# A change to a kernel

A Trainium2 kernel in Tile. Each change is traced through the code before it is run; then its result is given, and at the end why.

## The inputs

From the reference program:

~~~python
D_MODEL = 1024
BATCH = 1
SEQ = 256
DEPTH = 2
CHUNK = 64
HEAD_DIM = 64
N_SELF_HEADS = 12
N_DIFF_HEADS = 6
N_MEM_HEADS = 4
N_MEM = 256
SELF_WIDTH = N_SELF_HEADS * HEAD_DIM
MEM_WIDTH = N_MEM_HEADS * HEAD_DIM
IN_WIDTH = 3 * SELF_WIDTH + MEM_WIDTH
LEFT_CHUNKS = 8
BAND = (LEFT_CHUNKS + 1) * CHUNK
REL_CLIP = 128
N_REL = 2 * REL_CLIP + 1
Q_BLOCK = 128
D_FF = 2816
ROPE_THETA = 10000.0
EPS = 1e-6
NEG_INF = -1e30
N_MIXERS = 2
N_A_LAYERS = (DEPTH + 1) // 2
N_B_LAYERS = DEPTH // 2
DEPTH_2 = 1
N_MIXERS_2 = 3
N_LAYERS_A = len(range(0, DEPTH_2, N_MIXERS_2))
N_LAYERS_B = len(range(1, DEPTH_2, N_MIXERS_2))
N_LAYERS_C = len(range(2, DEPTH_2, N_MIXERS_2))
DEEPNORM_ALPHA = (2.0 * DEPTH_2) ** 0.25
DEEPNORM_BETA = (8.0 * DEPTH_2) ** -0.25
LN_EPS = 1e-5
A_HEADS = 8
A_HEAD_DIM = D_MODEL // A_HEADS
MOBA_BLOCK = 256
MOBA_TOPK = 3
MOBA_Q_CHUNK = 16
REL_BUCKETS = 32
REL_MAX_DIST = 128
B_GROUPS = 8
B_WIDTH = 2 * D_MODEL
B_CHUNK = 128
C_HEADS = 4
C_CHUNK = 64
def setup_inputs(seed=0):
    out = dict(first_inputs(seed))
    for name, value in second_inputs(seed + 1).items():
        if name != "x":
            out[name + "_2"] = value
    return out
def setup_inputs(seed=0):
    import zlib
    import numpy as np
    out = dict(_drawn_inputs(seed))
    spreads = {}
    factors = {'mem_norm': 6.696,
     'mem_q_norm': 8.0,
     'mem_k_norm': 8.0,
     'a_q_norm': 4.641,
     'a_k_norm': 6.18,
     'b_q_norm': 2.953,
     'b_k_norm': 2.827,
     'b_lambda_k1': 2.8,
     'b_lambda_k2': 2.752,
     'b_subln': 3.146,
     'moe_b_router_2': 2.833,
     'moe_b_gate_up_2': 8.0,
     'moe_b_down_2': 8.0}
    for name, (base, spread) in spreads.items():
        noise = np.random.default_rng([zlib.crc32(name.encode()), seed]).standard_normal(out[name].shape)
        drawn = base * np.exp(spread * noise) if base else spread * noise
        out[name] = __import__('jax').numpy.asarray(drawn.astype(out[name].dtype))
    for name, factor in factors.items():
        out[name] = (out[name] * factor).astype(out[name].dtype)
    return out
~~~

## The kernel

This version passes the check below. Parts that the changes do not touch are left out, as marked.

~~~python
import math
from contextlib import ExitStack
import numpy as np
import concourse.bass as bass
import concourse.tile as tile
from concourse import mybir
from concourse.masks import make_identity
F32 = mybir.dt.float32
F32R = mybir.dt.float32r
BF16 = mybir.dt.bfloat16
I32 = mybir.dt.int32
U32 = mybir.dt.uint32
AF = mybir.ActivationFunctionType
ALU = mybir.AluOpType
AX = mybir.AxisListType
PSUM = bass.MemoryType.PSUM
P = 128
D = 1024
KD = D // P
T = 256
NT = T // P
FF = 2816
FG = 256
NFG = FF // FG
RING = 4
RINGS = {"early": 4, "more": 1, "xt": 2, "merge": 2, "ring": RING, "parts": 6, "moe": 2}
NE = 32
LEAD = 2
EG = 2
GATHERED = 4
SLOTS = 64
AWAY = 1000.0
ROOT = (256.0 / 3) ** 2
ALPHA = 2.0 ** 0.25
BEGIN = ("t00 x00 x01 x02 x03 t01 x04 x05 x06 x07 w00 w01 w02 w03 r0 w10 t10 x10 x11 x12 x13 "
         "w11 t11 x14 x15 x16 x17 w12 w13 r1")
ORDER = (
# ... lines 38 to 42 left out
class Net:
    def __init__(self, tc, a):
        self.tc, self.nc, self.a = tc, tc.nc, a
        self.uid = 0
    def setup(self, ctx):
        nc, a = self.nc, self.a
        pool = lambda name, bufs, **kw: ctx.enter_context(self.tc.tile_pool(name=name, bufs=bufs, **kw))
# ... lines 50 to 55 left out
        self.smalls = pool("smalls", 8)
# ... lines 57 to 59 left out
        self.ps_tr = pool("ps_tr", 2, space=PSUM)
# ... lines 61 to 70 left out
    def pool(self, name, bufs, **kw):
        return self.tc.tile_pool(name=self.nm(name), bufs=bufs, reuse_waits="tile", **kw)
    def one(self, shape, name, dt=F32):
        return self.t(self.const, shape, dt, name)
    def mix_consts(self):
        nc, a = self.nc, self.a
        self.hgains = self.one([P, 6], "hgains")
        nc.sync.dma_start(self.hgains, a["h_gain"])
        for i in (0, 1, 4):
            g = self.hgain(i)
            nc.vector.tensor_scalar_mul(g, g, 0.125)
        self.sgain = self.one([P, 1], "sgain")
        nc.sync.dma_start(self.sgain, a["sub_gain"])
        nc.vector.tensor_scalar_mul(self.sgain, self.sgain, 1.0 - (0.8 - 0.6 * math.exp(-0.3)))
    def nm(self, base):
        self.uid += 1
        return f"{base}_{self.uid}"
    def t(self, pool, shape, dt, tag, bufs=None):
        kw = {} if bufs is None else {"bufs": bufs}
        return pool.tile(shape, dt, tag=tag, name=self.nm(tag), **kw)
    def scr(self, cols=512):
        return self.t(self.scratch, [P, 512], F32, "s")[:, :cols]
    def small(self, cols=1, dt=F32):
        return self.t(self.smalls, [P, cols], dt, f"c{cols}", bufs=8)
    def dgain(self, i):
        return self.dgains[:, i * KD:(i + 1) * KD]
    def hgain(self, i):
        return self.hgains[:, i:i + 1]
    def pair(self, pool):
        both = self.t(pool, [P, 2, KD, P], F32R, "w")
        return both[:, 0], both[:, 1]
    def load(self, src, pieces=1):
        raw = self.t(self.ring, [P, 2048], F32, "w")
        n = 2048 // pieces
        for i in range(pieces):
            self.nc.sync.dma_start(raw[:, i * n:(i + 1) * n], src[:, i * n:(i + 1) * n])
        return raw
    def split_steps(self, raw, pool=None):
        pool = pool or self.parts
        hi = self.t(pool, [P, 2048], F32R, "hi")
        lo = self.t(pool, [P, 2048], F32R, "lo")
        shared = self.shared
        def piece(i):
            s = slice(i * 512, (i + 1) * 512)
            self.nc.scalar.activation(hi[:, s], raw[:, s], AF.Copy)
            engine = self.nc.gpsimd if shared and i == 2 else self.nc.vector
            engine.tensor_tensor(lo[:, s], raw[:, s], hi[:, s].bitcast(F32), op=ALU.subtract)
        return (hi, lo), [lambda i=i: piece(i) for i in range(4)]
    def split(self, raw, pool=None):
        parts, steps = self.split_steps(raw, pool)
        for step in steps:
            step()
        return parts
    def unit(self, src, pool=None):
        return self.split(self.load(src), pool)
    def mm3(self, out, lh, ll, rh, rl, start, stop):
        mm = self.nc.tensor.matmul
        mm(out, lh, rh, start=start, stop=False)
        mm(out, lh, rl, start=False, stop=False)
        mm(out, ll, rh, start=False, stop=stop)
    def half_product(self, ps, xT, w, half, js=range(4)):
        hi, lo = xT
        wh, wl = w
        for j in js:
            s = slice(j * 512, (j + 1) * 512)
            self.mm3(ps, hi[:, j], lo[:, j], wh[:, s], wl[:, s], half == j == 0, half == 1 and j == 3)
    def project(self, xT, units):
        ps = self.t(self.ps_mm, [P, 512], F32, "mm")
        for half in range(2):
            self.half_product(ps, [z[:, 4 * half:4 * half + 4] for z in xT], units[half], half)
        return ps
    def rsqrt_steps(self, v, cols=1, tag=None):
        nc = self.nc
        y = self.small(cols) if tag is None else self.t(self.smalls, [P, cols], F32, tag)
        t = self.small(cols)
        def square():
            if cols == 1:
                return [lambda: nc.vector.scalar_tensor_tensor(t, y, v, y, op0=ALU.mult, op1=ALU.mult)]
            return [lambda: nc.vector.tensor_mul(t, y, v), lambda: nc.vector.tensor_mul(t, t, y)]
        step = lambda out, a, c, b, op: lambda: nc.vector.scalar_tensor_tensor(out, a, c, b, op0=op, op1=ALU.mult)
        return y, [lambda: nc.vector.tensor_scalar(y.bitcast(I32), v.bitcast(I32), -0.5, float(0x5F3759DF - (1 << 31)),
                                                   op0=ALU.mult, op1=ALU.add),
                   *square(), step(y, t, 3.0, y, ALU.subtract),
                   *square(), step(t, t, 40.0 / 3, t, ALU.subtract), step(y, t, 80.0, y, ALU.add)]
    def rsqrt(self, v, cols=1, tag=None):
        y, steps = self.rsqrt_steps(v, cols, tag)
        for step in steps:
            step()
        return y
    def rstd(self, x, eps):
        nc = self.nc
        ss = self.small()
        v = self.small()
        junk = self.t(self.scratch, [P, D], BF16, "s")
        nc.scalar.activation(junk, x, AF.Square, accum_out=ss)
        nc.vector.tensor_scalar(v, ss, ROOT / D, ROOT * eps, op0=ALU.mult, op1=ALU.add)
        return self.rsqrt(v, 1, "rs")
    def parts_of(self, ps, hi, lo, gain):
        nc = self.nc
        if gain is None:
            nc.scalar.activation(hi, ps, AF.Copy)
            nc.vector.tensor_sub(lo, ps, hi.bitcast(F32))
            return
        for j in range(ps.shape[1]):
            nc.scalar.activation(hi[:, j], ps[:, j], AF.Copy, scale=gain[:, j:j + 1])
        for j in range(ps.shape[1]):
            nc.vector.scalar_tensor_tensor(lo[:, j], ps[:, j], gain[:, j:j + 1], hi[:, j].bitcast(F32),
                                           op0=ALU.mult, op1=ALU.subtract)
    def transposed(self, src, hi, lo, gain=None):
        for h in range(2):
            self.transposed_half(src, hi, lo, gain, h)
    def transposed_half(self, src, hi, lo, gain, h):
        ps = self.t(self.ps_tr, [P, 4, P], F32, "tr")
        for j in range(4):
            k = 4 * h + j
            self.nc.tensor.transpose(ps[:, j], src[:, k * P:(k + 1) * P], self.ident)
        sl = slice(4 * h, 4 * h + 4)
        self.parts_of(ps, hi[:, sl], lo[:, sl], None if gain is None else gain[:, sl])
# ... lines 189 to 192 left out
        def turn(t, h):
            ps[t, h] = self.t(self.ps_tr, [P, 4, P], F32, "tr")
            for j in range(4):
                k = 4 * h + j
                nc.tensor.transpose(ps[t, h][:, j], self.x[t][:, k * P:(k + 1) * P], self.ident)
        def chunk(t, k):
            hi, lo = (z[:, k] for z in xT[t])
            src, g = ps[t, k // 4][:, k % 4], gain[:, k:k + 1]
            nc.scalar.activation(hi, src, AF.Copy, scale=g)
            nc.vector.scalar_tensor_tensor(lo, src, g, hi.bitcast(F32), op0=ALU.mult, op1=ALU.subtract)
        def rstd(t):
            rs[t] = self.rstd(self.x[t], 1e-6)
# ... lines 205 to 213 left out
    def enter(self, t, gain):
        hi, lo = self.pair(self.xt)
        self.transposed(self.x[t], hi, lo, gain)
        return (hi, lo), None if gain is None else self.rstd(self.x[t], 1e-6)
    def ffn(self, ins, gu, dn, then, hooks={}):
        with self.pool("ffp", 4) as self.ffp, self.pool("dparts", 2) as self.dparts:
            return self.ffn_body(ins, gu, dn, then, hooks)
    def ffn_body(self, ins, gu, dn, then, hooks):
        nc = self.nc
        acc = [[self.t(self.ps_acc, [P, 512], F32, f"acc{t}{h}") for h in range(2)] for t in range(NT)]
        guw, dnw, act, actT = {}, {}, {}, {}
        def gate_up(g, t):
            xT, rs = ins[t]
            ps = self.project(xT, guw[g])
            si, av = self.scr(FG), self.scr(FG)
            nc.scalar.activation(si, ps[:, :FG], AF.Silu, scale=rs)
            nc.vector.scalar_tensor_tensor(av, ps[:, FG:], rs, si, op0=ALU.mult, op1=ALU.mult)
            act[g, t] = av
        def turn(g, t, pool=None):
            ps = self.t(self.ps_tr, [P, 4, P], F32, "tr")
            for j in range(2):
                nc.tensor.transpose(ps[:, j], act[g, t][:, j * P:(j + 1) * P], self.ident)
            if pool is None:
                hi, lo = (self.t(self.ffp, [P, 2, P], F32R, "a" + p) for p in "hl")
            else:
                both = self.t(pool, [P, 2, 2, P], F32R, "s")
                hi, lo = both[:, 0], both[:, 1]
            self.parts_of(ps[:, :2], hi, lo, None)
            actT[g, t] = hi, lo
        def down(g, t):
            hi, lo = actT[g, t]
            wh, wl = dnw[g]
            for h in range(2):
                for j in range(2):
                    s = slice(j * D + h * 512, j * D + (h + 1) * 512)
                    self.mm3(acc[t][h], hi[:, j], lo[:, j], wh[:, s], wl[:, s],
                             g == 0 and j == 0, g == NFG - 1 and j == 1)
        def leave(t):
            for h in range(2):
                xs = self.x[t][:, h * 512:(h + 1) * 512]
                nc.vector.scalar_tensor_tensor(xs, acc[t][h], 0.5, xs, op0=ALU.mult, op1=ALU.add)
# ... lines 255 to 283 left out
        def second():
            down(last, 1)
            leave(1)
            return then(1)
        return [first, second]
    def head_norm(self, raw, heads, dh, eps=1e-6, pool=False):
        nc = self.nc
        sq = self.scr(heads * dh).rearrange("p (h d) -> p h d", h=heads)
        nc.gpsimd.tensor_tensor(sq, raw, raw, op=ALU.mult)
        v = self.small(heads)
        nc.vector.tensor_reduce(v, sq, axis=AX.X, op=ALU.add)
        nc.vector.tensor_scalar(v, v, ROOT / dh, ROOT * eps, op0=ALU.mult, op1=ALU.add)
        r = self.rsqrt(v, heads)
        engine = nc.gpsimd if pool else nc.vector
        engine.tensor_tensor(raw, raw, r.unsqueeze(2).to_broadcast([P, heads, dh]), op=ALU.mult)
    def turn_heads(self, raw, n, outs):
        nc = self.nc
        ps = self.t(self.ps_tr, [P, 4, P], F32, "tr")
        for j in range(n):
            nc.tensor.transpose(ps[:, j], raw[:, j * P:(j + 1) * P], self.ident)
        for first, count, dest, scale in outs:
            nc.scalar.activation(dest, ps[:, first:first + count], AF.Copy, scale=scale)
    def scores(self, qT, kT, nk, dh):
        nc = self.nc
        sc = [self.t(self.ps_acc, [P, 2, 256], F32, f"acc0{s}") for s in range(2)]
        for p in range(2):
            for s in range(2):
                if dh == 64:
                    q, k = (z[s * 64:(s + 1) * 64, p] for z in (qT, kT))
                else:
                    q, k = qT[:, 2 * p + s], kT[:, 2 * p + s]
                nc.tensor.matmul(sc[s][:, p, :nk], q, k, start=True, stop=True)
        return sc
# ... lines 317 to 343 left out
    def turn_blocks(self, blocks, dest, vector):
        nc = self.nc
        ps = self.t(self.ps_tr, [P, 4, P], F32, "tr")
        for i, b in enumerate(blocks):
            nc.tensor.transpose(ps[:, i], b, self.ident)
        src = ps[:, :len(blocks)]
        if len(dest.shape) == 4:
            src = src.rearrange("p (a b) q -> p a b q", a=dest.shape[1])
        if vector:
            nc.vector.tensor_copy(dest, src)
        else:
            nc.scalar.activation(dest, src, AF.Copy)
    def turn_causal(self, e, t, heads, pT):
        for b in range(t + 1):
            self.turn_blocks([e[:, h, b * P:(b + 1) * P] for h in range(heads)], pT[:, :, t + b], b == 0)
    def weigh(self, pT, v, dh, o_hi, o_lo):
        nc = self.nc
        per = P // dh
# ... lines 362 to 372 left out
    def mem_enter(self, l):
        self.mem = []
        for t in range(NT):
            m = self.t(self.ffp, [P, D], F32, "mem", bufs=1)
            self.nc.sync.dma_start(m, self.a["mem"][t * P:(t + 1) * P])
            hi, lo = (self.t(self.ffp, [P, KD, P], F32R, f"mem{p}", bufs=2) for p in "hl")
            self.transposed(m, hi, lo, self.dgain(4 + l))
            self.mem.append(((hi, lo), self.rstd(m, 1e-6)))
# ... lines 381 to 407 left out
    def rope_tables(self):
        nc, a = self.nc, self.a
        S = self.scr
# ... lines 411 to 462 left out
    def merge_into(self, oT, w_out):
        self.oT, self.mps, self.mw, self.mu = oT, {}, w_out, {}
# ... lines 465 to 476 left out
    def mixer(self, l, ins, then):
        with self.pool("mix", 1) as self.mix, self.pool("att", 2) as self.att:
            return self.mixer_body(l, ins, then)
    def mixer_body(self, l, ins, then):
# ... lines 481 to 487 left out
        qT, kT, bias, pT, sums, w, raws, probs, outs = ({} for _ in range(9))
        w_in = a["w_in"][l]
        chunks = {0: 0, "m": 2, 1: 4, 2: 6}
        def dest(c):
            return [z[:, chunks[c]:chunks[c] + 2] for z in oT]
        def pj_mem_v(t):
            if t == 0:
                w["m"] = [self.unit(w_in[3, h]) for h in range(2)]
            xT, rs = ins[t]
            ps = self.project(xT, w["m"])
            raw = raws["m", t] = self.scr(256)
            nc.scalar.activation(raw, ps[:, :256], AF.Copy, scale=rs)
            nc.scalar.activation(v[:, t, :256], ps[:, 256:], AF.Copy, scale=rs)
            self.head_norm(raw.rearrange("p (h d) -> p h d", h=4), 4, 64)
        def pj_v(t):
            if t == 0:
                w["v"] = [self.unit(w_in[4, h]) for h in range(2)]
            xT, rs = ins[t]
            ps = self.project(xT, w["v"])
            nc.scalar.activation(v[:, t, 256:], ps, AF.Copy, scale=rs)
# ... lines 508 to 520 left out
        def turn(c, t):
            sl = slice(t * P, (t + 1) * P)
            if c == "m":
                self.turn_heads(raws[c, t], 2, [(0, 2, qmT[:, :, sl], self.hgain(l))])
                return
            if t == 0:
                qT[c] = self.t(self.mix, [P, 2, T], F32, "qT", bufs=2)
                kT[c] = self.t(self.mix, [P, 2, T], F32, "kT", bufs=2)
            gq, gk = (1.0, 1.0) if diff else (self.hgain(4), self.hgain(5))
            self.turn_heads(raws[c, t], 4, [(0, 2, qT[c][:, :, sl], gq), (2, 2, kT[c][:, :, sl], gk)])
# ... lines 531 to 589 left out
        def turn_out(c):
            ps = self.t(self.ps_tr, [P, 4, P], F32, "tr")
            for i in range(4):
                nc.tensor.transpose(ps[:, 2 * (i % 2) + i // 2], outs[c][:, i * P:(i + 1) * P], self.ident)
            ps = ps.rearrange("p (h t) q -> p h (t q)", t=NT)
            hi, lo = dest(c)
            nc.scalar.activation(hi, ps, AF.Copy, scale=self.sgain)
            nc.vector.scalar_tensor_tensor(lo, ps, self.sgain, hi.bitcast(F32), op0=ALU.mult, op1=ALU.subtract)
        def out_mem():
            ps = self.t(self.ps_acc, [P, 2, 256], F32, f"acc1{self.pv}")
            self.pv = 1 - self.pv
            for p in range(2):
                for s in range(2):
                    for b in range(2):
                        h = 2 * p + s
                        nc.tensor.matmul(ps[64 * s:64 * s + 64, p], self.vm[:, b, h * 64:(h + 1) * 64],
                                         pT["m"][p][:, s, b], start=b == 0, stop=b == 1)
            self.parts_of(ps, *dest("m"), None)
        def product(h, t):
            self.merge(h, t, range(4))
        def chunk(h, t, c):
            self.merge(h, t, (2 * c + 2, 2 * c + 3))
            if c == 2:
                xs = self.x[t][:, h * 512:(h + 1) * 512]
                nc.vector.tensor_add(xs, xs, self.mps[t, h])
        def enter(t):
            left.append(then(0) if t == 0 else lambda: then(1))
        def alone():
            self.shared = False
        left = []
# ... lines 620 to 688 left out
        def turn(c, t):
            g = c // 2
            sl = slice(t * P, (t + 1) * P)
            hs = slice(c % 2 * 2, c % 2 * 2 + 2)
            self.turn_heads(raws[c, t], 4, [(0, 2, qT[g][:, hs, sl], P ** -0.5), (2, 2, kT[g][:, hs, sl], 1.0)])
        def pj_v(c, t):
            if t == 0:
                w["v", c] = [self.unit(a["w_in2"][4 + c, h]) for h in range(2)]
            ps = self.project(ins[t][0], w["v", c])
            nc.scalar.activation(v[:, t, c * 512:(c + 1) * 512], ps, AF.Copy)
        def attend(c, t):
            nk = (t + 1) * P
            sc = self.scores(qT[c][:, :, t * P:(t + 1) * P], kT[c][:, :, :nk], nk, 128)
            probs[c, t], _ = self.softmax(sc, nk, lambda h: bias[c][h // 2][:, h % 2, 256 - nk:])
        def flip(c, t):
            if t == 0:
                pT[c] = self.t(self.att, [P, 4, 3, P], F32, "pT")
            self.turn_causal(probs[c, t], t, 4, pT[c])
        def out(c):
            both = self.t(self.keep, [P, 2, 4, T], F32R, "qk" if c else "oT")
            oT.append([both[:, 0], both[:, 1]])
            self.weigh(pT[c], lambda h, b: v[:, b, c * 512 + h * 128:c * 512 + (h + 1) * 128], 128, *oT[c])
# ... lines 711 to 739 left out
        def late():
            flip(1, 1)
            out(1)
        return late
    def moe_consts(self):
# ... lines 745 to 749 left out
        both = self.scr(2 * KD * NE).rearrange("p (i k n) -> p i k n", i=2, k=KD)
        b_r, rows = self.scr(NE), self.scr(2 * NE).rearrange("p (i n) -> p i n", i=2)
# ... lines 752 to 775 left out
        self.before = self.one([P, P], "before", BF16)
        nc.gpsimd.affine_select(self.before, self.ones, pattern=[[1, P]], compare_op=ALU.is_gt, fill=0.0,
                                base=0, channel_multiplier=-1)
    def land(self):
        nc = self.nc
        x = self.x
        half = [slice(h * 512, (h + 1) * 512) for h in range(2)]
        st = [self.t(self.smalls, [P, 2, 6], F32, "st", bufs=2) for t in range(NT)]
        mv = [self.t(self.smalls, [P, 2], F32, "mv", bufs=2) for t in range(NT)]
        less = [self.t(self.smalls, [P, 1], F32, "less", bufs=2) for t in range(NT)]
        r, steps, lg = {}, {}, {}
        def add(t, h):
            xs = x[t][:, half[h]]
            nc.vector.scalar_tensor_tensor(xs, xs, ALPHA, self.mps[t, h], op0=ALU.mult, op1=ALU.add)
            nc.vector.bn_stats(st[t][:, h], xs)
        def stats(t):
            nc.vector.bn_aggr(mv[t], st[t])
            v = self.small()
            nc.vector.tensor_scalar(v, mv[t][:, 1:2], ROOT, ROOT * 1e-5, op0=ALU.mult, op1=ALU.add)
            nc.vector.tensor_scalar_mul(less[t], mv[t][:, :1], -1.0)
            r[t], steps[t] = self.rsqrt_steps(v, 1, "rs")
        def step(t, n):
            for _ in range(n):
                steps[t].pop(0)()
        def norm(t, h):
            xs = x[t][:, half[h]]
            nc.vector.tensor_scalar(xs, xs, less[t], r[t], op0=ALU.add, op1=ALU.mult)
        def turned(t):
            xT = []
            for h in range(2):
                ps = self.t(self.ps_tr, [P, 4, P], F32, "tr")
                for j in range(4):
                    k = 4 * h + j
                    nc.tensor.transpose(ps[:, j], x[t][:, k * P:(k + 1) * P], self.ident)
                xh = self.scr().rearrange("p (k q) -> p k q", k=4)
                nc.scalar.activation(xh, ps, AF.Copy)
                xT.append(xh)
            return xT
        def product(t, xT):
            lg[t] = ps = self.t(self.ps_acc, [P, 4, P], F32, f"acc1{t}")
            for k in range(KD):
                nc.tensor.matmul(ps[:, 0, :NE], xT[k // 4][:, k % 4], self.w_r[:, k], start=k == 0, stop=k == KD - 1)
        with self.tc.manual_schedule(engines={mybir.EngineType.DVE, mybir.EngineType.Activation}):
# ... lines 819 to 834 left out
            step(1, len(steps[1]))
            route = [self.route(t, lg[t], less[t], r[t]) for t in range(NT)]
            def go(t, n):
                for _ in range(n):
                    next(route[t], None)
# ... lines 840 to 847 left out
            go(0, 1)
            hot = [self.one_hot(0, slice(0, EG))]
            banks = self.gather_banks()
            for k in range(GATHERED):
                if k == 2:
                    go(1, 5)
                self.gather_tile(0, k, hot[0], banks[k // 2][:, k % 2], k % 2 == 0, False)
            hot.append(self.one_hot(1, slice(0, EG)))
        return hot, banks
    def route(self, t, ps, less, r):
        nc = self.nc
        lg = self.one([P, NE], f"logit{t}")
        nc.vector.scalar_tensor_tensor(lg, self.gain_r, less, ps[:, 0, :NE], op0=ALU.mult, op1=ALU.add)
        yield
        nc.vector.scalar_tensor_tensor(lg, lg, r, self.bias_r, op0=ALU.mult, op1=ALU.add)
        yield
        top = self.one([P, 8], f"top{t}")
        ix = self.small(8, U32)
        ixf = self.small(8)
        nc.vector.max(top, lg)
        yield
        nc.vector.max_index(ix, top, lg)
        yield
        nc.vector.tensor_copy(ixf, ix)
        sel = self.small(NE)
        yield
        nc.vector.tensor_scalar(sel, self.ids, ixf[:, 0:1], None, op0=ALU.is_equal)
        for j in range(1, 3):
            yield
            nc.vector.scalar_tensor_tensor(sel, self.ids, ixf[:, j:j + 1], sel, op0=ALU.is_equal, op1=ALU.add)
        ch = self.one([P, NE], f"ch{t}", BF16)
        yield
        nc.vector.scalar_tensor_tensor(ch, self.ids, ixf[:, 3:4], sel, op0=ALU.is_equal, op1=ALU.add)
        self.chosen.append(ch)
        yield
        for u in range(t):
            nc.tensor.matmul(ps[:, 1, :NE], self.ones, self.chosen[u], start=u == 0, stop=False)
        nc.tensor.matmul(ps[:, 1, :NE], self.before, ch, start=t == 0, stop=True)
        pos = self.one([P, NE], f"pos{t}")
# ... lines 887 to 902 left out
    def plan_rest(self):
        nc = self.nc
        ps = self.t(self.ps_tr, [P, 4, P], F32, "tr")
        for t in range(NT):
            nc.tensor.matmul(ps[:, 0, :NE], self.ones, self.chosen[t], start=t == 0, stop=t == NT - 1)
        cnt = self.small(NE)
        nb = self.small(NE)
        nc.vector.tensor_copy(cnt, ps[:, 0, :NE])
        nc.vector.tensor_scalar(nb, cnt, float(SLOTS), None, op0=ALU.is_gt)
        for r in range(2, T // SLOTS):
            nc.vector.scalar_tensor_tensor(nb, cnt, float(r * SLOTS), nb, op0=ALU.is_gt, op1=ALU.add)
        end = self.t(self.moep, [P, NE], F32, "rest_end")
        first = self.t(self.moep, [P, NE], F32, "rest_first")
        nc.vector.tensor_copy(end, nb)
        step = 1
        while step < NE:
            old = self.small(NE)
            nc.vector.tensor_copy(old, end)
            nc.vector.tensor_add(end[:, step:], old[:, step:], old[:, :NE - step])
            step *= 2
        nc.vector.tensor_sub(first, end, nb)
        total = self.t(self.moep, [P, 1], I32, "rest_total")
        nc.vector.tensor_copy(total, end[:, NE - 1:])
        return [total, first, end]
    def rest(self, n, first, end, pick, spare, acc, ln):
        nc, a = self.nc, self.a
        turn = self.t(self.moep, [P, 1], F32, "turn")
        nc.vector.memset(turn, 0.0)
        with self.tc.For_i(0, n, 1):
            here, late = self.small(NE), self.small(NE)
            junk = self.small(NE)
            nc.vector.tensor_scalar(here, end, turn, None, op0=ALU.is_gt)
            nc.vector.tensor_scalar(late, first, turn, None, op0=ALU.is_gt)
            nc.vector.tensor_sub(here, here, late)
            def at(v, start=0.0):
                r = self.small()
                nc.vector.tensor_tensor_reduce(junk, v, here, 1.0, start, ALU.mult, ALU.add, r)
                return r
            ef = at(self.ids)
            ei = self.small(1, I32)
            nc.vector.tensor_copy(ei, ef)
            base = at(first)
            nc.vector.tensor_sub(base, turn, base)
            nc.vector.tensor_scalar(base, base, 1.0, float(SLOTS), op0=ALU.add, op1=ALU.mult)
            nc.vector.tensor_scalar_add(turn, turn, 1.0)
            pos, gate = [], []
            for t in range(NT):
                p = at(self.pos[t])
                nc.vector.tensor_sub(p, p, base)
                pos.append(p)
                gate.append(at(self.gates[t]))
            pk = self.t(self.smalls, [P, 2], F32, "pkr")
            for h in range(2):
                nc.vector.tensor_copy(pk[:, h:h + 1], at(pick[:, :, h]))
            hot = [self.one_hot_of(t, pos[t]) for t in range(NT)]
            xg = self.scr().rearrange("p (k s) -> p k s", k=KD)
            self.gather(hot, xg)
            gT = self.back(self.gated(hot, gate, 1), 1)
            e = nc.sync.value_load(ei[:1, :1], min_val=0, max_val=NE - 1)
            gu, dn = a["w_gu"][bass.ds(e, 1)], a["w_dn"][bass.ds(e, 1)]
            def load(i, src):
                nc.sync.dma_start(spare[i % 2], src)
                return spare[i % 2]
            banks = self.gate_up_banks(pk)
            for k in range(KD):
                self.gate_up(banks[0], xg[:, k], load(k, gu[0, k * P:(k + 1) * P]), k)
            y = self.down(self.turn_act(self.gated_unit(*banks)),
                          lambda i: load(i, dn[0, i * 256:(i + 1) * 256].rearrange("(c p) d -> p c d", c=2)))
            for h in range(2):
                hs = slice(64 * h, 64 * h + 64)
                for t in range(NT):
                    so_far = self.scr()
                    nc.vector.tensor_copy(so_far, acc[t][h])
                    nc.tensor.matmul(acc[t][h], self.ident, so_far, start=True, stop=False)
                    nc.tensor.matmul(acc[t][h], gT[t][hs, 0], y[hs], start=False, stop=True)
            self.finish(acc, ln)
    def bias_rows(self):
        nc = self.nc
        self.brow = rows = self.one([P, 2, 512], "brow", F32R)
        for gu in range(2):
            raw = self.scr()
            nc.gpsimd.dma_start(raw, self.a["b_gu"][:, gu])
            hi = self.t(self.scratch, [P, 512], F32R, "s")
            nc.vector.tensor_copy(hi, raw)
            for h in range(2):
                a, b = slice(64 * h, 64 * h + 32), slice(64 * h + 32, 64 * h + 64)
                nc.vector.tensor_copy(rows[a, gu], raw[a])
                nc.vector.tensor_sub(rows[b, gu], raw[b], hi[b].bitcast(F32))
        self.pick = pick = self.one([P, NE, 2], "pick")
        nc.gpsimd.memset(pick, 0.0)
        for i in range(4):
            s = slice(32 * i, 32 * i + 32)
            nc.gpsimd.tensor_copy(pick[s, :, i // 2], self.ident[s, s])
    def gather_banks(self):
        return [self.t(pool, [P, 2, 256], F32, tag)[:, :, :EG * SLOTS] for pool, tag in
                ((self.ps_acc, "acc00"), (self.ps_acc, "acc01"), (self.ps_tr, "tr"), (self.ps_tr, "tr"))]
    def gather_tile(self, t, k, hot, out, start, stop):
        self.nc.tensor.matmul(out, self.x[t][:, k * P:(k + 1) * P], hot, start=start, stop=stop)
    def gathered(self, k2, ps, xg):
        n = xg.shape[-1]
        for j in range(2):
            k = 2 * k2 + j
            g, b = (self.ln1[:, i:i + 1] for i in (k, KD + k))
            if j:
                self.nc.scalar.activation(xg[:, k], ps[:, j, :n], AF.Identity, scale=g, bias=b)
            else:
                self.nc.vector.tensor_scalar(xg[:, k], ps[:, j, :n], g, b, op0=ALU.mult, op1=ALU.add)
    def gather(self, hot, xg):
        n = xg.shape[-1]
        for k2 in range(KD // 2):
            ps = self.t(self.ps_tr, [P, 2, 256], F32, "tr")
            for j in range(2):
                for t in range(NT):
                    self.gather_tile(t, 2 * k2 + j, hot[t], ps[:, j, :n], t == 0, t == NT - 1)
            self.gathered(k2, ps, xg)
    def one_hot(self, t, es):
        return self.one_hot_of(t, self.pos[t][:, es])
    def one_hot_of(self, t, pos):
        n = pos.shape[-1]
        shape = [P, n, SLOTS]
        oh = self.scr(n * SLOTS)
        self.nc.vector.tensor_tensor(oh.rearrange("p (e s) -> p e s", e=n),
                                     self.slots.unsqueeze(1).to_broadcast(shape),
                                     pos.unsqueeze(2).to_broadcast(shape), op=ALU.is_equal)
        return oh
    def gated(self, hot, gate, n):
        out = []
        for t in range(NT):
            g = self.scr(n * 2 * SLOTS).rearrange("p (e c s) -> p e c s", e=n, c=2)
            for c in range(2):
                self.nc.vector.tensor_mul(g[:, :, c], hot[t].rearrange("p (e s) -> p e s", e=n),
                                          gate[t].unsqueeze(2).to_broadcast([P, n, SLOTS]))
            out.append(g)
        return out
    def back(self, gated, n):
        nc = self.nc
        out = []
        for t in range(NT):
            ps = self.t(self.ps_tr, [P, 4, P], F32, "tr")
            for e in range(n):
                nc.tensor.transpose(ps[:, e], gated[t][:, e].rearrange("p c s -> p (c s)"), self.ident)
            gT = self.t(self.moep, [P, n, P], F32, f"back{t}") if n > 1 else self.scr(P).unsqueeze(1)
            nc.scalar.activation(gT, ps[:, :n], AF.Copy, scale=1.0 / 1.702)
            out.append(gT)
        return out
    def expert_units(self):
        a = self.a
        gu = lambda e, ks: (a["w_gu"][e, k * P:(k + 1) * P] for k in ks)
        yield from gu(0, range(LEAD))
        for e in range(NE):
            yield from gu(e, range(LEAD, KD))
            if e + 1 < NE:
                yield from gu(e + 1, range(LEAD))
            for i in range(4):
                yield a["w_dn"][e, i * 256:(i + 1) * 256].rearrange("(c p) d -> p c d", c=2)
    def fetch(self, src=None):
        i = self.loads % sum(RINGS.values())
        self.loads += 1
        for name, n in RINGS.items():
            if i < n:
                break
            i -= n
        tag = "w" if name != "parts" else ("hi", "lo")[i % 2]
        raw = self.t(self.rings[name], [P, 2048], F32, tag)
        if self.loads == NE * 12:
            for c in range(2):
                self.nc.sync.dma_start(raw[:, c * D:(c + 1) * D], src[:, c])
        elif src is not None:
            self.nc.sync.dma_start(raw, src)
        return raw
    def prefetch(self, name, n=None):
        if name not in self.rings:
            self.rings[name] = self.ctx.enter_context(self.pool(name, RINGS[name], side="right"))
        self.ahead += [self.fetch(next(self.units)) for _ in range(n or RINGS[name])]
    def unit_of_expert(self):
        return self.ahead.pop(0) if self.ahead else self.fetch(next(self.units))
    def gate_up_banks(self, pick):
        nc = self.nc
        ps = [self.t(self.ps_mm, [P, 512], F32, "mm") for _ in range(2)]
        pk = self.t(self.scratch, [P, 512], F32R, "s")[:, :2 * SLOTS].rearrange("p (h s) -> p h s", h=2)
        nc.gpsimd.tensor_copy(pk, pick.unsqueeze(2).to_broadcast([P, 2, SLOTS]))
        return ps, pk.rearrange("p h s -> p (h s)")
    def gate_up(self, ps, xk, w, k):
        for gu in range(2):
            for h in range(2):
                c = gu * D + h * 512
                self.nc.tensor.matmul(ps[gu][64 * h:64 * h + 64], xk, w[:, c:c + 512], start=k == 0, stop=False)
    def gated_unit(self, ps, pk):
        nc = self.nc
        for gu in range(2):
            nc.tensor.matmul(ps[gu], pk, self.brow[:, gu], start=False, stop=True)
        g, u = self.scr(), self.scr()
        nc.vector.tensor_scalar_min(g, ps[0], 7.0)
        nc.scalar.activation(g, g, AF.Silu, scale=1.702)
        nc.vector.tensor_scalar(u, ps[1], 7.0, -7.0, op0=ALU.min, op1=ALU.max)
        nc.vector.scalar_tensor_tensor(u, u, 1.0, g, op0=ALU.add, op1=ALU.mult)
        return u
    def turn_act(self, u):
        nc = self.nc
        pt = self.t(self.ps_tr, [P, 4, P], F32, "tr")
        for j in range(4):
            nc.tensor.transpose(pt[:, j], u[:, j * P:(j + 1) * P], self.ident)
        aT = self.scr().rearrange("p (j s) -> p j s", j=4)
        nc.scalar.activation(aT, pt, AF.Copy)
        return aT
    def down(self, aT, unit):
        nc = self.nc
        py = self.t(self.ps_tr, [P, 512], F32, "tr")
        for i in range(4):
            w = unit(i)
            for c in range(2):
                h, j = i // 2, i % 2 * 2 + c
                for d in range(2):
                    nc.tensor.matmul(py[64 * d:64 * d + 64], aT[:, j, 64 * h:64 * h + 64],
                                     w[:, c * D + d * 512:c * D + d * 512 + 512],
                                     start=i == 0 and c == 0, stop=i == 3 and c == 1)
        y = self.scr()
        nc.vector.tensor_copy(y, py)
        return y
    def moe(self):
        with self.pool("moe", RINGS["moe"]) as self.rings["moe"], self.pool("moep", 1) as self.moep:
            self.moe_body()
    def down_bias(self, acc):
        nc = self.nc
        bd = [self.t(self.scratch, [NE, 512], F32, "s") for h in range(2)]
        for h in range(2):
            nc.gpsimd.dma_start(bd[h], self.a["b_dn"][:, h * 512:(h + 1) * 512])
        for t in range(NT):
            ps = self.t(self.ps_tr, [P, 4, P], F32, "tr")
            nc.tensor.transpose(ps[:NE, 0], self.gates[t], self.ident)
            gT = self.scr(P)[:NE]
            nc.vector.tensor_copy(gT, ps[:NE, 0])
            for h in range(2):
                nc.tensor.matmul(acc[t][h], gT, bd[h], start=False, stop=False)
    def moe_body(self):
        nc, a = self.nc, self.a
        hot, banks = self.land()
        acc = [[None, None], [None, None]]
        group, bank, back = {}, {}, {}
        def start(e):
            bank[e] = self.gate_up_banks(self.pick[:, e])
            if e % EG == 0:
                es = slice(e, e + EG)
                xg = self.t(self.moep, [P, KD, EG * SLOTS], F32, "xg")
                group[e // EG] = xg, [self.one_hot(t, es) for t in range(NT)] if e else hot
                if e:
                    self.gather(group[e // EG][1], xg)
        def product(e, k):
            xg, hot = group[e // EG]
            if e == 0 and k % 2 == 0:
                for j in range(2):
                    for t in range(0 if k >= GATHERED else 1, NT):
                        self.gather_tile(t, k + j, hot[t], banks[k // 2][:, j], t == j == 0, t == j == 1)
                self.gathered(k // 2, banks[k // 2], xg)
            j = e % EG
            self.gate_up(bank[e][0], xg[:, k, j * SLOTS:(j + 1) * SLOTS], self.unit_of_expert(), k)
        def weights(e):
            if e == 0:
                for t in range(NT):
                    self.gate(t)
            es = slice(e, e + EG)
            back[e // EG] = self.back(self.gated(group[e // EG][1], [g[:, es] for g in self.gates], EG), EG)
        def residual(t):
            tiles = []
            for h in range(2):
                ps = self.t(self.ps_tr, [P, 4, P], F32, "tr")
                xT = self.scr().rearrange("p (k q) -> p k q", k=4)
                for j in range(4):
                    k = 4 * h + j
                    nc.tensor.transpose(ps[:, j], self.x[t][:, k * P:(k + 1) * P], self.ident)
                    g, b = (self.ln1_alpha[:, i:i + 1] for i in (k, KD + k))
                    nc.vector.tensor_scalar(xT[:, j], ps[:, j], g, b, op0=ALU.mult, op1=ALU.add)
                tiles.append(xT)
            return tiles
        def add_residual(t, tiles):
            for h in range(2):
                for j in range(4):
                    nc.tensor.matmul(acc[t][h][:, j * P:(j + 1) * P], tiles[h][:, j], self.ident, start=False, stop=False)
        def combine(e, y):
            gT = back[e // EG]
            for t in range(NT):
                for h in range(2):
                    hs = slice(64 * h, 64 * h + 64)
                    if e == 0:
                        acc[t][h] = self.t(self.ps_acc, [P, 512], F32, f"acc{t}{h}")
                    nc.tensor.matmul(acc[t][h], gT[t][hs, e % EG], y[hs], start=e == 0, stop=e == NE - 1)
        start(0)
        for k in range(LEAD):
            product(0, k)
        for e in range(NE):
            for k in range(LEAD, KD):
                product(e, k)
                if e and k == LEAD:
                    combine(e - 1, y)
                    if e == 1:
                        self.down_bias(acc)
                    if e == NE // 2:
                        add_residual(0, residual(0))
                    if e == NE - 1:
                        last = residual(1)
            if e == 2:
                plan = self.plan_rest()
            if e == 5:
                plan[0] = nc.values_load(plan[0][:1, :1], min_val=0, max_val=T * 4 // SLOTS)
            if e == NE - 1:
                break
            u = self.gated_unit(*bank[e])
            if e % EG == 0:
                weights(e)
            start(e + 1)
            product(e + 1, 0)
            aT = self.turn_act(u)
            for k in range(1, LEAD):
                product(e + 1, k)
            y = self.down(aT, lambda i: self.unit_of_expert())
        with self.tc.manual_schedule(engines={mybir.EngineType.PE}):
            u = self.gated_unit(*bank[e])
            add_residual(1, last)
            y = self.down(self.turn_act(u), lambda i: self.unit_of_expert())
        spare = [self.fetch() for _ in range(2)]
        ln = self.fetch(a["ln2"])
        combine(NE - 1, y)
        self.finish(acc, ln)
        self.rest(*plan, self.pick, spare, acc, ln)
    def finish(self, acc, ln):
        nc = self.nc
        less, r, steps, z = {}, {}, {}, {}
        half = [slice(h * 512, (h + 1) * 512) for h in range(2)]
        g, b = ln[:, :D], ln[:, D:]
        def stats(t):
            st = self.t(self.smalls, [P, 2, 6], F32, "st", bufs=2)
            for h in range(2):
                nc.vector.bn_stats(st[:, h], acc[t][h])
            mv = self.t(self.smalls, [P, 2], F32, "mv", bufs=2)
            nc.vector.bn_aggr(mv, st)
            v = self.small()
            less[t] = self.t(self.smalls, [P, 1], F32, "less", bufs=2)
            nc.vector.tensor_scalar(v, mv[:, 1:2], ROOT, ROOT * 1e-5, op0=ALU.mult, op1=ALU.add)
            nc.vector.tensor_scalar_mul(less[t], mv[:, :1], -1.0)
            r[t], steps[t] = self.rsqrt_steps(v)
        def centre(t, h):
            z[t, h] = self.scr()
            if t and h:
                nc.vector.scalar_tensor_tensor(z[t, h], acc[t][h], less[t], g[:, half[h]], op0=ALU.add, op1=ALU.mult)
            else:
                nc.scalar.activation(z[t, h], acc[t][h], AF.Identity, bias=less[t])
                nc.gpsimd.tensor_tensor(z[t, h], z[t, h], g[:, half[h]], op=ALU.mult)
        def scale(t, h):
            nc.vector.scalar_tensor_tensor(z[t, h], z[t, h], r[t], b[:, half[h]], op0=ALU.mult, op1=ALU.add)
            nc.sync.dma_start(self.out[t * P:(t + 1) * P, half[h]], z[t, h])
        with self.tc.manual_schedule(engines={mybir.EngineType.DVE}):
            stats(0)
            centre(0, 0)
            centre(0, 1)
            stats(1)
            centre(1, 0)
            for pair in zip(steps[0], steps[1]):
                for step in pair:
                    step()
            scale(0, 0)
            centre(1, 1)
            scale(0, 1)
            scale(1, 0)
            scale(1, 1)
def halves(w):
    K, N = w.shape
    return w.reshape(K // 512, 4, P, N // 512, 512).transpose(3, 0, 2, 1, 4).reshape(N // 512, K // 512, P, 2048)
def gate_up_units(g, u):
    both = np.stack([g.reshape(D, NFG, FG), u.reshape(D, NFG, FG)], 2)
    return halves(both.reshape(D, NFG * 512))
def down_units(w):
    return w.reshape(NFG, 2, P, D).transpose(0, 2, 1, 3).reshape(NFG, P, 2048)
def rows(v):
    return np.broadcast_to(np.asarray(v).reshape(1, -1), (P, np.asarray(v).size))
def buckets(rel):
    n = np.maximum(rel, 0)
    large = 16 + (np.log(np.maximum(n, 1) / 16) / math.log(8) * 16).astype(np.int32)
    return np.where(n < 16, n, np.minimum(large, 31))
def layout(z):
    z = {k: np.asarray(v) for k, v in z.items()}
    o = {"x": z["x"][0], "mem": z["mem"][0], "pos": z["positions"].reshape(NT, P).T}
    o["freq"] = rows(1.0 / np.float32(10000.0) ** (np.arange(0, 64, 2, dtype=np.float32) / np.float32(64)))
    cols = lambda v: v.reshape(KD, P).T
    o["d_gain"] = np.concatenate([cols(z[n][l]) for n in ("ffn1_norm", "mix_norm", "mem_norm", "ffn2_norm")
                                  for l in range(2)], 1)
    hg = [z["mem_q_norm"][0], z["mem_q_norm"][1], z["mem_k_norm"][0], z["mem_k_norm"][1],
          z["a_q_norm"][0], z["a_k_norm"][0]]
    o["h_gain"] = np.stack([np.concatenate([v, v]) for v in hg], 1)
    o["sub_gain"] = z["b_subln"].reshape(P, 1)
    o["b_gain"] = rows(np.concatenate([z["b_q_norm"][0], z["b_k_norm"][0]]))
    o["lam"] = rows(np.concatenate([z["b_lambda_" + n][0] for n in ("q1", "k1", "q2", "k2")]))
    for i in "12":
        o["gu" + i] = np.stack([gate_up_units(z[f"ffn{i}_w_gate"][l], z[f"ffn{i}_w_up"][l]) for l in range(2)])
# ... lines 1296 to 1299 left out
    w = z["w_in"]
    q, k, v, qm = (w[:, :, s] for s in (slice(0, 768), slice(768, 1536), slice(1536, 2304), slice(2304, 2560)))
    w = np.concatenate([np.concatenate([q[:, :, c * 256:(c + 1) * 256], k[:, :, c * 256:(c + 1) * 256]], 2)
                        for c in range(3)] + [qm, v], 2)
# ... lines 1304 to 1311 left out
    o["m_bias"] = z["rel_bias_2"].T[:, buckets(rel)].transpose(1, 0, 2).reshape(P, 2, 4, 256)
    o["ln2"] = rows(np.concatenate([z["ln_g_2"][0, 1], z["ln_b_2"][0, 1]]))
    o["ln1_cols"] = np.concatenate([cols(z["ln_g_2"][0, 0]), cols(z["ln_b_2"][0, 0])], 1)
    o["w_r"] = z["moe_w_router_2"][0].reshape(KD, P, NE).transpose(1, 0, 2)
    o["b_r"] = rows(z["moe_b_router_2"][0])
    bg = z["moe_b_gate_up_2"][0].reshape(NE, 2, 2, 512).transpose(2, 0, 1, 3)
    o["b_gu"] = np.stack([bg, bg], 1).reshape(P, 2, 512)
    o["b_dn"] = z["moe_b_down_2"][0]
    o["w_gu"] = z["moe_w_gate_up_2"][0]
    o["w_dn"] = z["moe_w_down_2"][0]
    return {k: np.ascontiguousarray(v) for k, v in o.items()}
def build(tc, a, out):
    net = Net(tc, a)
    with ExitStack() as ctx:
        net.ctx, net.out = ctx, out
        net.setup(ctx)
        net.dense()
        net.moe()
def kernel(**inputs):
    import concourse.bacc as bacc
    from concourse.bass_utils import run_bass_kernel_spmd
    arrays = layout(inputs)
    nc = bacc.Bacc("TRN2", target_bir_lowering=False, num_devices=1)
    aps = {n: nc.dram_tensor(n, v.shape, mybir.dt.from_np(v.dtype), kind="ExternalInput").ap()
           for n, v in arrays.items()}
    out = nc.dram_tensor("out", (T, D), F32, kind="ExternalOutput").ap()
    with tile.TileContext(nc) as tc:
        build(tc, aps, out)
    r = run_bass_kernel_spmd(nc, [arrays], core_ids=[0])
    return r.results[0]["out"].reshape(1, T, D)
~~~

## The check

Each version is built for the chip and then run in the instruction-level simulator with its race detector on. The run must end, and the outputs must be finite and agree with the reference within bounds. A version can fail by a data race, a semaphore race, a deadlock, NaN or inf, wrong values, a read of memory that it has not written, or a refusal by the build. The simulator fills memory that was never written with NaN and refuses most reads of bytes that still belong to an earlier tile. Tile gives a tile its slot at its first write; tiles of one tag take their slots in the order in which the code first writes them, while other ready work may be reordered; a deadlock over slots is found when the kernel is built.

## Change 1, to the kernel above

~~~diff
--- before.py
+++ after.py
@@ -975,7 +975,7 @@
                     nc.vector.tensor_copy(so_far, acc[t][h])
                     nc.tensor.matmul(acc[t][h], self.ident, so_far, start=True, stop=False)
                     nc.tensor.matmul(acc[t][h], gT[t][hs, 0], y[hs], start=False, stop=True)
-            self.finish(acc, ln)
+            self.finish(acc, [ln])
     def bias_rows(self):
         nc = self.nc
         self.brow = rows = self.one([P, 2, 512], "brow", F32R)
@@ -1054,7 +1054,11 @@
             if e + 1 < NE:
                 yield from gu(e + 1, range(LEAD))
             for i in range(4):
-                yield a["w_dn"][e, i * 256:(i + 1) * 256].rearrange("(c p) d -> p c d", c=2)
+                if e + 1 < NE:
+                    yield a["w_dn"][e, i * 256:(i + 1) * 256].rearrange("(c p) d -> p c d", c=2)
+                else:
+                    rows, cols = (slice(j * 512, (j + 1) * 512) for j in (i % 2, i // 2))
+                    yield a["w_dn"][e, rows, cols].rearrange("(c p) d -> p c d", c=4)
     def fetch(self, src=None):
         i = self.loads % sum(RINGS.values())
         self.loads += 1
@@ -1066,7 +1070,7 @@
         raw = self.t(self.rings[name], [P, 2048], F32, tag)
         if self.loads == NE * 12:
             for c in range(2):
-                self.nc.sync.dma_start(raw[:, c * D:(c + 1) * D], src[:, c])
+                self.nc.sync.dma_start(raw[:, c * D:(c + 1) * D], src[:, 2 * c:2 * c + 2])
         elif src is not None:
             self.nc.sync.dma_start(raw, src)
         return raw
@@ -1117,6 +1121,19 @@
                                      w[:, c * D + d * 512:c * D + d * 512 + 512],
                                      start=i == 0 and c == 0, stop=i == 3 and c == 1)
         y = self.scr()
+        nc.vector.tensor_copy(y, py)
+        return y
+    def down_half(self, aT, h, unit):
+        nc = self.nc
+        py = self.t(self.ps_tr, [P, 512], F32, "tr")[:, :256]
+        for r in range(2):
+            w = unit()
+            for j in range(4):
+                for q in range(2):
+                    nc.tensor.matmul(py[64 * q:64 * q + 64], aT[:, j, 64 * r:64 * r + 64],
+                                     w[:, j * 512 + q * 256:j * 512 + (q + 1) * 256],
+                                     start=r == j == 0, stop=r == 1 and j == 3)
+        y = self.scr(256)
         nc.vector.tensor_copy(y, py)
         return y
     def moe(self):
@@ -1185,7 +1202,7 @@
                     hs = slice(64 * h, 64 * h + 64)
                     if e == 0:
                         acc[t][h] = self.t(self.ps_acc, [P, 512], F32, f"acc{t}{h}")
-                    nc.tensor.matmul(acc[t][h], gT[t][hs, e % EG], y[hs], start=e == 0, stop=e == NE - 1)
+                    nc.tensor.matmul(acc[t][h], gT[t][hs, e % EG], y[hs], start=e == 0, stop=False)
         start(0)
         for k in range(LEAD):
             product(0, k)
@@ -1200,6 +1217,12 @@
                         add_residual(0, residual(0))
                     if e == NE - 1:
                         last = residual(1)
+                        alone = self.scr().rearrange("p (t q s) -> p t q s", t=NT, q=2)
+                        nc.gpsimd.memset(alone, 0.0)
+                        for t in range(NT):
+                            for q in range(2):
+                                s = slice(64 * q, 64 * q + 64)
+                                nc.gpsimd.tensor_copy(alone[s, t, q], back[e // EG][t][s, e % EG])
             if e == 2:
                 plan = self.plan_rest()
             if e == 5:
@@ -1218,23 +1241,29 @@
         with self.tc.manual_schedule(engines={mybir.EngineType.PE}):
             u = self.gated_unit(*bank[e])
             add_residual(1, last)
-            y = self.down(self.turn_act(u), lambda i: self.unit_of_expert())
-        spare = [self.fetch() for _ in range(2)]
-        ln = self.fetch(a["ln2"])
-        combine(NE - 1, y)
-        self.finish(acc, ln)
+            aT = self.turn_act(u)
+            def half(h):
+                y = self.down_half(aT, h, self.unit_of_expert)
+                for t in range(NT):
+                    for q in range(2):
+                        nc.tensor.matmul(acc[t][h][:, q * 256:(q + 1) * 256], alone[:, t, q], y, start=False, stop=q == 1)
+            half(0)
+            rows = []
+            def others():
+                half(1)
+                rows.extend(self.fetch(src) for src in (None, None, a["ln2"]))
+            self.finish(acc, rows, others)
+        *spare, ln = rows
         self.rest(*plan, self.pick, spare, acc, ln)
-    def finish(self, acc, ln):
+    def finish(self, acc, rows, others=lambda: None):
         nc = self.nc
         less, r, steps, z = {}, {}, {}, {}
         half = [slice(h * 512, (h + 1) * 512) for h in range(2)]
-        g, b = ln[:, :D], ln[:, D:]
+        st = [self.t(self.smalls, [P, 2, 6], F32, "st", bufs=2) for t in range(NT)]
         def stats(t):
-            st = self.t(self.smalls, [P, 2, 6], F32, "st", bufs=2)
-            for h in range(2):
-                nc.vector.bn_stats(st[:, h], acc[t][h])
+            nc.vector.bn_stats(st[t][:, 1], acc[t][1])
             mv = self.t(self.smalls, [P, 2], F32, "mv", bufs=2)
-            nc.vector.bn_aggr(mv, st)
+            nc.vector.bn_aggr(mv, st[t])
             v = self.small()
             less[t] = self.t(self.smalls, [P, 1], F32, "less", bufs=2)
             nc.vector.tensor_scalar(v, mv[:, 1:2], ROOT, ROOT * 1e-5, op0=ALU.mult, op1=ALU.add)
@@ -1243,14 +1272,19 @@
         def centre(t, h):
             z[t, h] = self.scr()
             if t and h:
-                nc.vector.scalar_tensor_tensor(z[t, h], acc[t][h], less[t], g[:, half[h]], op0=ALU.add, op1=ALU.mult)
+                nc.vector.scalar_tensor_tensor(z[t, h], acc[t][h], less[t], rows[-1][:, half[h]],
+                                               op0=ALU.add, op1=ALU.mult)
             else:
                 nc.scalar.activation(z[t, h], acc[t][h], AF.Identity, bias=less[t])
-                nc.gpsimd.tensor_tensor(z[t, h], z[t, h], g[:, half[h]], op=ALU.mult)
+                nc.gpsimd.tensor_tensor(z[t, h], z[t, h], rows[-1][:, half[h]], op=ALU.mult)
         def scale(t, h):
-            nc.vector.scalar_tensor_tensor(z[t, h], z[t, h], r[t], b[:, half[h]], op0=ALU.mult, op1=ALU.add)
+            b = rows[-1][:, D + h * 512:D + (h + 1) * 512]
+            nc.vector.scalar_tensor_tensor(z[t, h], z[t, h], r[t], b, op0=ALU.mult, op1=ALU.add)
             nc.sync.dma_start(self.out[t * P:(t + 1) * P, half[h]], z[t, h])
         with self.tc.manual_schedule(engines={mybir.EngineType.DVE}):
+            for t in range(NT):
+                nc.vector.bn_stats(st[t][:, 0], acc[t][0])
+            others()
             stats(0)
             centre(0, 0)
             centre(0, 1)
~~~

### Trace

1. The hunks, in order.
- `rest`: passes `[ln]` to `finish`.
- `expert_units`: the last expert's four down units become 512 rows × 512 columns, `c=4`.
- `fetch`: the last unit's two DMAs read `src[:, 2 * c:2 * c + 2]`.
- New `down_half`: PSUM tag "tr", `py` [128, 256], `y = self.scr(256)`.
- `combine`: `stop=False` always.
- New scratch tile `alone` [P, 2, 2, 128], tag "s", written by GpSimd.
- The tail: `half(h)` accumulates into `acc[t][h]`; `finish` is called inside the PE `manual_schedule`; the fetches move into `others`.
- `finish`: both `st` tiles are made first, the h=0 statistics are hoisted, gain and bias come from `rows[-1]`.

2. Do the new units hold what `down_half` expects? With `j in (i % 2, i // 2)`, i=0 is rows 0:512, columns 0:512; i=1 is rows 512:1024, columns 0:512; i=2 and i=3 repeat the rows for columns 512:1024. `half(0)` draws i=0,1 as r=0,1, and `half(1)` draws i=2,3. The landed tile holds `w[p, j*512 + d] = W[r*512 + j*128 + p, h*512 + d]`. In the old `down`, `aT[:, j, 64*h:64*h+64]` met row `i*256 + c*128 = h*512 + j*128`. The new code pairs `aT[:, j, 64*r:...]` with row `r*512 + j*128`, the same contraction. The largest slice ends at 3·512+512 = 2048, in bounds.

3. Is the split load still the last unit? Each expert yields 8+4 = 12 units, so `self.loads == NE * 12` = 384 is i=3 of expert 31. `src[:, 0:2]` is [128, 2, 512] = 1024 elements for `raw[:, 0:1024]`, and `src[:, 2:4]` fills 1024:2048. The three fetches in `others` come after `half(1)`, as loads 385 to 387, so spare, spare and `ln` take the ring positions they had. The destination is 2-D and the source 3-D with equal counts, the form `dma_start(raw, src)` already takes for the `c=2` units.

4. PSUM bits in `down_half`. Python reads `start=r == j == 0` as a chain, true for both q on the first trip. q=0 writes partitions 0:64, q=1 partitions 64:128. The Trainium skill, PSUM — Partial Sum Buffer, states that the first-matmul flag clears the written-bits of the bank only on the quadrants that matmul writes, so q=1's start leaves q=0's group alone. The later 14 matmuls add. `tensor_copy(y, py)` reads 128 × 256, all written. The result is `y[64q + s, d]` = slot s, column `h*512 + q*256 + d`.

5. Does `alone` pick the right rows? `gated` stores the gated one-hot twice (`c=2`), so after the transpose in `back` partitions 0:64 and 64:128 of `gT` both hold slot weights by token. `back[15]` is made in `weights(30)`, one trip earlier, and column `e % EG` = 1 is expert 31. It lives in SBUF under tag `back{t}`, legal for GpSimd. `memset(alone, 0.0)` covers all 512 columns, then `alone[s, t, q]` takes [64, 128] from the same partitions. The matmul `alone[:, t, q]` × `y` contracts 128 partitions, with zeros where the other q sits, and `y` is finite there. Output [128 tokens, 256] goes to `acc[t][h][:, q*256:]`, the column range of step 4. Memset and copies write one tile, so Tile orders them.

6. Accumulation into `acc`. `combine(0)` starts the whole bank on 128 partitions and sets every bit. `down_bias`, `add_residual` and `combine(1..30)` add. The new matmuls have `start=False` and add. Each bank receives `stop` at q=1, its last write. `add_residual(1, last)` precedes `half(0)`, and the same page states that matmuls start and complete in program order. `bn_stats(st[t][:, 0], acc[t][0])` follows `half(0)`; `half(1)` writes the tiles `acc[t][1]`, other banks, so no collision arises. In `rest` each bank is restarted with `start=True` after the copy, unchanged.

7. Scratch slots: does `alone` exhaust tag "s"? The size of `self.scratch` is in the lines of `setup` left out. The tiles can be counted. Old tail: `last` (2) is live until `add_residual`, with `pk`, `g`, `u`: 5. Then `u`, `aT`, `y`, then four `z`. New tail: `alone` adds one, 6 at that point. After `add_residual`: `alone`, `aT`, and two `y`: 4 at most. The `z` tiles follow once those are read. In the passing `rest`, `hot` (2), `xg` and `gated` (2) are live together, 5, then `gT` (2) joins `xg` while `gated` is still read; `xg`, `gT` (2), `pk`, `g`, `u` make 6 only if `xg` is unreleased, which it need not be. Even with 5 slots, `g` and `u` waiting on `last` would be stuck, because `add_residual` stands behind `gated_unit`'s matmuls only, which need `pk` alone. Correcting that: PE runs those matmuls and then `add_residual`, which needs neither `g` nor `u`, so `last` is released and `g`, `u` proceed. The first-write order is `last`, `alone`, `g`, `u`, `aT`, `y0`, `y1`, `z`; at `y1` only `alone` and possibly `aT` must still be held. No cycle shows.

8. Forced orders. DVE: copy `y0`, `bn_stats` h=0 twice, copy `y1`, `stats(0)`. PE: down half 0, four `acc` matmuls, down half 1, four more. The `bn_stats` need PE's first four, which need `y0`, earlier on DVE. PE's second four need `y1`, which waits behind the `bn_stats`, already satisfiable. `py` has two "tr" slots: `pt` is freed by the ACT copy, `py0` by the `y0` copy. The waits all point backward.

9. The "st" tag, `bufs=2`. Both tiles are written at the top and fill both slots; `land`'s pair was released long before. `st[0][:, 1]` is written in `stats(0)` before `bn_aggr(mv, st[0])`, and likewise for t=1. In `rest`, the loop body makes a fresh pair after the earlier pair's last read.

10. `rows`. It is empty on entry and filled by `others()` before the first `centre`. `rows[-1]` is `ln`: columns `half[h]` are the gain, `D + h*512` the bias, matching `ln2`'s layout. `*spare, ln = rows` gives two spares, first written in `rest`. `ln`'s slot waits for an earlier weight unit, consumed by PE before `half(1)` ends.

11. Nesting. The DVE `manual_schedule` now opens inside the PE one. The two name disjoint engines. Whether the builder permits this is not in the printed lines, and the Trainium skill does not say.

12. Weighing. Indices, bits, writers and orders all close on printed lines. The riskiest new access is the matmul into `acc[t][h][:, q * 256:(q + 1) * 256]` reading all 128 partitions of `alone`; `nc.gpsimd.memset(alone, 0.0)` and the `start=e == 0` in `combine` close it. What remains open is the nested schedule (a possible refusal) and the unseen scratch depth (a possible deadlock), neither shown to fail. The forecast is a pass.

Verdict before the run: it passes the check (chance of passing: 70 in 100).

### Result

The version passed the check.

## Why change 1 passed

A near version failed with a data race:

~~~text
PsumBankConflict: PSUM bank conflict (core 0): PE WRITE(acc00_1810_10449) and the earlier PE WRITE(acc00_1810_10449) both use PSUM bank 0, partitions 0-31, and nothing orders them: the earlier instruction is PE instruction #7266 and engine PE is only synchronized with PE instructions through #7265. PSUM collision: two Tensor Engine matmuls from different row tiles (stationary operands at SBUF partitions 0 and 64, tiling mode 64x128) write the same PSUM bank quadrant (partitions 0-127 and 0-127) without ordering. The PE array runs different row tiles of one tiling mode concurrently; on trn2 this is NRT error 1004 (PSUM_COLLISION) at 4 or more fp32 columns per matmul and silently wrong sums at [cut]
~~~

From that version to this one:

~~~diff
--- before.py
+++ after.py
@@ -1218,4 +1218,10 @@
                     if e == NE - 1:
                         last = residual(1)
+                        alone = self.scr().rearrange("p (t q s) -> p t q s", t=NT, q=2)
+                        nc.gpsimd.memset(alone, 0.0)
+                        for t in range(NT):
+                            for q in range(2):
+                                s = slice(64 * q, 64 * q + 64)
+                                nc.gpsimd.tensor_copy(alone[s, t, q], back[e // EG][t][s, e % EG])
             if e == 2:
                 plan = self.plan_rest()
@@ -1238,10 +1244,8 @@
             aT = self.turn_act(u)
             def half(h):
-                y, gT = self.down_half(aT, h, self.unit_of_expert), back[e // EG]
+                y = self.down_half(aT, h, self.unit_of_expert)
                 for t in range(NT):
                     for q in range(2):
-                        s = slice(64 * q, 64 * q + 64)
-                        nc.tensor.matmul(acc[t][h][:, q * 256:(q + 1) * 256], gT[t][s, e % EG], y[s],
-                                         start=False, stop=q == 1)
+                        nc.tensor.matmul(acc[t][h][:, q * 256:(q + 1) * 256], alone[:, t, q], y, start=False, stop=q == 1)
             half(0)
             rows = []
~~~

The place most likely to break was the last expert's write into `acc[t][h][:, q * 256:(q + 1) * 256]`, two matmuls into one bank.

The near version used `gT[t][s, e % EG]` and `y[s]` with `s = slice(64 * q, 64 * q + 64)`. Its stationary operands started at SBUF partitions 0 and 64, so q=0 and q=1 ran on different row tiles and both wrote partitions 0-127 of one tile. The message reports this for `acc00`: tiling mode 64x128, same bank, nothing ordering them. The rule stands in the message and in the Trainium skill, PSUM — Partial Sum Buffer: different row tiles may not access one bank at the same time, and software must order them. The two agree.

This version contracts all 128 partitions through `alone[:, t, q]` and `y`. Both matmuls use the whole array, so no two row tiles meet. `nc.gpsimd.memset(alone, 0.0)` cancels the other half's rows.

`combine` keeps its 64-row slices `hs`, but h=0 and h=1 write `acc[t][0]` and `acc[t][1]`, different tiles. `down` puts `aT[:, j, 64 * h:64 * h + 64]` on all 128 partitions, slicing only columns. Behaviour on a chip: not run.

The trace in hindsight. The trace named the right access but closed it on values alone: step 5 showed the zeros make the 128-partition contraction correct, and step 12 credited the memset and `start=e == 0`. It never asked about two TensorE writes from different row tiles; for collisions, step 6 tested only PE against `bn_stats`.

Step 7's first suspicion, "`g` and `u` waiting on `last` would be stuck", was false, and the step withdrew it: `add_residual` needs neither tile. Step 7 rested on the left-out depth of `self.scratch`, step 11 on unknown builder behaviour. The pass settles both: the nested `manual_schedule` builds, and no slot deadlock arises.

To carry over. When a change makes consecutive matmuls write the same PSUM tile, compare the start partitions of their stationary operands. 64-row slices at partitions 0 and 64 are different row tiles; where both, in one tiling mode, write the same bank quadrant with nothing ordering them, they conflict, and separate banks, an explicit order, or a zero-padded 128-row operand each cures it.
